# A change to a kernel

A Trainium2 kernel in raw Bass. Each change is traced through the code before it is run; then its result is given, and at the end why.

## The inputs

From the reference program:

~~~python
D_MODEL = 2048
BATCH = 1
SEQ = 256
DEPTH = 1
HEAD_DIM = 64
N_Q_HEADS = 16
N_KV_HEADS = 4
ATTN_WIDTH = N_Q_HEADS * HEAD_DIM
KV_WIDTH = N_KV_HEADS * HEAD_DIM
WINDOW = 128
BLOCK = 128
RWKV_HEAD = 64
N_RWKV_HEADS = 16
RWKV_WIDTH = N_RWKV_HEADS * RWKV_HEAD
DECAY_LORA = 64
AAA_LORA = 64
MV_LORA = 32
GATE_LORA = 160
RWKV_GN_EPS = 64e-5
ATTN_COLS = ATTN_WIDTH + 2 * KV_WIDTH
SHIFT_WIDTH = 3 * RWKV_WIDTH + DECAY_LORA + AAA_LORA + GATE_LORA
IN_WIDTH = ATTN_COLS + SHIFT_WIDTH + 2 * D_MODEL
N_GROUPS = 4
EXPERTS_PER_GROUP = 8
N_EXPERTS = N_GROUPS * EXPERTS_PER_GROUP
TOP_K = 2
EXPERT_HIDDEN = D_MODEL // 4
MOE_BLOCK = 128
NORM_EPS = 1e-5
kernel_name = "hybrid_swa_rwkv7_hmoe"
~~~

The reference program's inputs, by name, type and shape:

~~~text
x: float32 [1, 256, 2048]
attn_norm_w: float32 [1, 2048]
w_in: float32 [1, 2048, 8992]
shift_mix: float32 [1, 3360]
attn_sinks: float32 [1, 16]
rwkv_w0: float32 [1, 1024]
rwkv_w_up: float32 [1, 64, 1024]
rwkv_a0: float32 [1, 1024]
rwkv_a_up: float32 [1, 64, 1024]
rwkv_g_up: float32 [1, 160, 1024]
rwkv_k_k: float32 [1, 1024]
rwkv_k_a: float32 [1, 1024]
rwkv_r_k: float32 [1, 16, 64]
rwkv_ln_w: float32 [1, 1024]
rwkv_ln_b: float32 [1, 1024]
vres_down: float32 [0, 2048, 32]
vres_mix: float32 [0, 32]
vres_up: float32 [0, 32, 1024]
vres_v0: float32 [0, 1024]
w_branch_a: float32 [1, 1024, 2048]
w_branch_b: float32 [1, 1024, 2048]
w_out: float32 [1, 2048, 2048]
ffn_norm_w: float32 [1, 2048]
router_group_w: float32 [1, 2048, 4]
router_group_b: float32 [1, 4]
router_expert_w: float32 [1, 2048, 32]
router_expert_b: float32 [1, 32]
expert_w_gate: float32 [1, 32, 2048, 512]
expert_w_up: float32 [1, 32, 2048, 512]
expert_w_down: float32 [1, 32, 512, 2048]
final_norm_w: float32 [2048]
~~~

## The kernel

This version passes the check below. Parts that the changes do not touch are left out, as marked.

~~~python
import concourse.bass as bass
from concourse import mybir
from contextlib import ExitStack
F32 = mybir.dt.float32
F32R = mybir.dt.float32r
I32 = mybir.dt.int32
ALU = mybir.AluOpType
ACT = mybir.ActivationFunctionType
AX = mybir.AxisListType
P = 128
TOK = 256
TT = TOK // P
# ... lines 13 to 25 left out
CAP = 32
# ... lines 27 to 56 left out
def constants():
# ... lines 58 to 73 left out
    lv = [(t < x) & (t // (2 * b) == x // (2 * b)) & (t // b != x // b) for b in (1, 2, 4, 8, 16, 32)]
# ... lines 75 to 85 left out
def half_at(product, half):
    return len(HALF_PS) * half + HALF_PS.index(product) + 1
# ... lines 88 to 101 left out
def hybrid_layer(nc, a, out):
    with ExitStack() as ctx:
# ... lines 104 to 106 left out
        def S(name):
            if name not in sems:
                sems[name] = ctx.enter_context(nc.semaphore(name))
            return sems[name]
# ... lines 111 to 130 left out
        ps = ctx.enter_context(nc.psum_tensor("ps", [P, 8, 512], F32))
# ... lines 132 to 147 left out
        def C(name, n=None, at=0):
            w = dict(CONST_COLS)[name]
            return cst[:, CC[name] + at:CC[name] + at + (n or w)]
# ... lines 151 to 156 left out
        def rep(ap, n):
            return ap.unsqueeze(2).to_broadcast([ap.shape[0], ap.shape[1], n])
        def tile16(ap):
            return ap.unsqueeze(1).to_broadcast([P, 16, 64])
# ... lines 161 to 167 left out
        def U(i, n=1):
            return A(T0 + 1024 * i, 1024 * n)
# ... lines 170 to 247 left out
        NL = NQ + 6
        NG = NL + 2
# ... lines 250 to 269 left out
        def _(sp):
            def load(n, dst, src, turn=0, per=0):
                if per or n >= RING:
                    sp.wait_ge(S("chunk_used"), turn * per + (n - RING + 1))
# ... lines 274 to 303 left out
            for c in range(8):
                sp.wait_ge(S("chunk_used"), NM + 5 + c if c < 2 else NO + c - 1)
# ... lines 306 to 308 left out
                if 2 <= c < 6:
                    if c == 2:
                        sp.wait_ge(S("v_used"), UM)
                    if c == 4:
                        sp.wait_ge(S("chunk_used"), NO)
# ... lines 314 to 323 left out
            sp.wait_ge(S("chunk_used"), NE)
# ... lines 325 to 363 left out
        def _(pool):
# ... lines 365 to 374 left out
            for hh in range(HALVES):
                pool.wait_ge(S("lt_done"), hh + 1)
                for lv in range(1, 6):
                    if lv > 1:
                        pool.wait_ge(S("v1_ps"), 10 * hh + 2 * (lv - 1))
                    pool.tensor_tensor(U(6).rearrange("p (g x) -> p g x", g=16),
                                       U(8).rearrange("p (g x) -> p g x", g=16),
                                       tile16(C("lvlT", 64, 64 * lv)), ALU.mult).then_inc(S("ltm_done"), 1)
# ... lines 383 to 396 left out
        def _(pe):
# ... lines 398 to 491 left out
            def gate_mm(count):
                for m in range(gate_part[0], gate_part[0] + count):
                    tile, k = divmod(m, KT)
                    b, t = divmod(tile, TT)
                    n = NG + 2 * b + k // 8
                    if k == 0 and tile >= 2 * GD + 2:
                        pe.wait_ge(S("gate_out"), tile - 1)
                    if k % 8 == 0:
                        full(n)
                    last = mm(ps[:, 6 + tile % 2, :], hT[:, k, 128 * t:128 * t + 128], slot(n)[:, k % 8, :],
                              start=k == 0, stop=k == KT - 1)
                    if t and k % 8 == 7:
                        last.then_inc(S("chunk_used"), 1)
                    elif k == KT - 1:
                        last.then_inc(S("gate_ps"), 1)
                gate_part[0] += count
# ... lines 508 to 512 left out
            pe.wait_ge(S("gate_out"), 4)
            for u in range(4):
# ... lines 515 to 523 left out
                gate_mm((10, 10, 17, 17)[u])
                if u == 0:
                    pe.wait_ge(S("gate_out"), 2 * GD)
# ... lines 527 to 531 left out
                gate_mm((2, 2, 3, 3)[u])
# ... lines 533 to 540 left out
                gate_mm(1)
# ... lines 542 to 545 left out
            def across(cp, hp):
                return slice(64 * (cp ^ hp), 64 * (cp ^ hp) + 64)
# ... lines 548 to 551 left out
            for hh in range(HALVES):
# ... lines 553 to 562 left out
                for j in range(HJ):
# ... lines 564 to 566 left out
                    else:
                        wl = mm(ps[:, t, :], C("ones")[0:1, :], w0row[0:1, hc:hc + 512], start=False, stop=True)
# ... lines 569 to 572 left out
                gate_mm(1)
                pe.wait_ge(S("sg_done"), hh + 1)
                for j in range(HJ):
                    for t in range(TT):
                        for cp in range(2):
                            q = slice(64 * cp, 64 * cp + 64)
                            o = 256 * (j % 2) + 128 * t
                            last = mm(ps[:, 4 * (1 - cp) + j // 2, o:o + 128], U(4)[q, 512 * t + 128 * j:512 * t + 128 * j + 128],
                                      C("tri")[q].rearrange("p (w n) -> p w n", w=2)[:, :, 64 * cp:64 * cp + 64],
                                      start=True, stop=True)
                last.then_inc(S("half_ps"), 1)
                pe.wait_ge(S("sq_done"), hh + 1)
                pe.wait_ge(S("a_done"), hh + 1)
# ... lines 586 to 603 stand in the diff
                for cp, hp, ci, j in pairs:
                    r, q, c = slice(64 * hp, 64 * hp + 64), slice(64 * cp, 64 * cp + 64), 2 * ci + cp
                    last = mm(ps[q, hp, 256 * ci + 64 * j:256 * ci + 64 * j + 64], tk(AR[r, j, 0, :], c), tk(BT[r, j, :], c),
# ... lines 607 to 609 left out
                pe.wait_ge(S("bon_done"), hh + 1)
                for cp, hp, ci, j in pairs:
                    r, q, c = slice(64 * hp, 64 * hp + 64), slice(64 * cp, 64 * cp + 64), 2 * ci + cp
# ... lines 613 to 619 stand in the diff
                    r, q, c = slice(64 * hp, 64 * hp + 64), slice(64 * cp, 64 * cp + 64), 2 * ci + cp
                    last = mm(ps[q, 2 * hp + ci, 128 * j:128 * j + 128], tk(KTT[r, j, :], c),
                              AR[r, j, :, 64 * c:64 * c + 64], start=True, stop=True)
                last.then_inc(S("half_ps"), 1)
                for cp, hp, ci, j in pairs:
                    r = slice(64 * hp, 64 * hp + 64)
                    last = mm(ps[across(cp, hp), 4 + hp, 256 * ci + 64 * j:256 * ci + 64 * j + 64],
                              tk(AR[r, j, 0, :], 2 * ci + cp), C("ident")[r, 64 * hp:64 * hp + 64], start=True, stop=True)
                last.then_inc(S("half_ps"), 1)
                gate_mm(2)
                pe.wait_ge(S("mt_done"), hh + 1)
# ... lines 631 to 634 left out
                for cp, hp, ci, j in pairs:
                    q = slice(64 * cp, 64 * cp + 64)
# ... lines 637 to 645 left out
                for lv in range(1, 6):
                    pe.wait_ge(S("ltm_done"), 5 * hh + lv)
                    pe.wait_ge(S("x_done"), 10 * hh + 2 * lv)
                    for cp, hp, ci, j in pairs:
                        q = slice(64 * cp, 64 * cp + 64)
# ... lines 651 to 654 left out
                    gate_mm(2 if lv == 1 else 1)
                    if lv == 1:
                        pe.wait_ge(S("mv_done"), hh + 1)
                        pe.wait_ge(S("kt_done"), hh + 1)
                    pe.wait_ge(S("v1_done"), 10 * hh + 2 * lv)
                    pe.wait_ge(S("xt_done"), 12 * hh + 2 * lv)
                    if lv < 5:
                        for cp, hp, ci, j in pairs:
                            q, w = slice(64 * cp, 64 * cp + 64), across(cp, hp)
# ... lines 664 to 667 left out
                    for hp in range(2):
                        for cp, ci, j in quads:
                            w = across(cp, hp)
# ... lines 671 to 676 stand in the diff
                    q, w = slice(64 * cp, 64 * cp + 64), across(cp, hp)
                    last = mm(ps[q, 2 + 2 * hp + ci, 128 * j:128 * j + 128], blk(U(13), hp, ci, j)[w],
                              blk(MVA, hp, ci, j, 128)[w], start=True, stop=True)
                last.then_inc(S("half_ps"), 1)
                gate_mm(2)
# ... lines 682 to 686 left out
                for cp, hp, ci, j in pairs:
                    q, r, o = slice(64 * cp, 64 * cp + 64), slice(64 * hp, 64 * hp + 64), slice(256 * ci + 64 * j, 256 * ci + 64 * j + 64)
                    last = mm(ps[r, cp, o], nA(hp, ci, j)[q], blk(U(9), hp, ci, j)[q], start=True, stop=True)
                last.then_inc(S("half_ps"), 1)
                for cp, hp, ci, j in pairs:
# ... lines 692 to 702 stand in the diff
                    y = ps[across(cp, hp), hp, o]
                    mm(y, blk(U(11), hp, ci, j)[q], blk(U(7), hp, ci, j)[q], start=True, stop=False)
# ... lines 705 to 711 left out
                for c in (1, 2):
# ... lines 713 to 715 left out
                    for j in range(HJ):
                        for hp in range(2):
                            r = slice(64 * hp, 64 * hp + 64)
# ... lines 719 to 722 left out
                    gate_mm(1)
                pe.wait_ge(S("s_done"), 2 * hh + 2)
                for c in (1, 2, 3):
                    ci, cp = divmod(c, 2)
                    for j in range(HJ):
                        for hp in range(2):
                            r = slice(64 * hp, 64 * hp + 64)
# ... lines 730 to 736 stand in the diff
                    mm(o, g1w[:, hc + 128 * j:hc + 128 * j + 128], lz[:, 1, :], start=True, stop=False)
                    last = mm(o, g2w[0:32, hc + 128 * j:hc + 128 * j + 128], lz[0:32, 2, :], start=False, stop=True)
                last.then_inc(S("half_ps"), 1)
                pe.wait_ge(S("yn_done"), hh + 1)
                for j in range(HJ):
                    for ci in range(2):
# ... lines 743 to 750 stand in the diff
                    for n, k in enumerate(ks):
                        for p, (w, x) in enumerate(PRODUCTS):
# ... lines 753 to 814 left out
            AM = rs[:, 0:64].rearrange("p (a e) -> p a e", a=TT)
            mm(ps[:, 2, 0:32], C("upper"), AM[:, 0, :], start=True, stop=True)
            mm(ps[:, 3, 0:32], C("upper"), AM[:, 1, :], start=True, stop=False)
            mm(ps[:, 3, 0:32], C("ones"), AM[:, 0, :], start=False, stop=True).then_inc(S("pos_ps"), 1)
            mm(ps[:, 1, 0:32], C("ones"), AM[:, 0, :], start=True, stop=False)
            mm(ps[:, 1, 0:32], C("ones"), AM[:, 1, :], start=False, stop=True).then_inc(S("count_ps"), 1)
# ... lines 821 to 953 left out
        def _(act):
# ... lines 955 to 986 left out
            f(rstd[:, 2:4], rstd[:, 2:4], ACT.Sqrt).then_inc(S("rt_done"), 1)
# ... lines 988 to 1032 left out
            def gate_out():
                q = gate_tile[0]
                gate_tile[0] += 1
                b, t = divmod(q, 2)
                if b < GD:
                    act.wait_ge(S("w_used"), 4 + UZ + UQ + UL + 8 * b + 8)
                else:
                    act.wait_ge(*((S("chunk_used"), NG + 2 * b + 2) if t else (S("gate_ps"), b + 1 - GD)))
                if q >= 2:
                    act.wait_ge(S(f"gate_stored{t}"), 16 * b)
                f(gtmp[:, t, :], ps[:, GD_BANK[b] + t if b < GD else 6 + t, :], ACT.Sigmoid, scale=rstd[:, 4 + t:5 + t])\
                    .then_inc(S("gate_out"), 1)
                act.wait_ge(S("gate_out"), q + 1)
                act.dma_start(gate_d[:, t, 512 * b:512 * b + 512], gtmp[:, t, :]).then_inc(S(f"gate_stored{t}"), 16)
            for x in range(UX + LAG):
# ... lines 1048 to 1065 left out
                elif e >= UQ + UL and (e - UQ - UL) % 8 == 7:
                    if e == UQ + UL + 7:
                        act.wait_ge(S("z_done"), 4 + 27)
                    gate_out()
                    gate_out()
# ... lines 1071 to 1082 left out
            for u in range(4):
                n, hg = divmod(u, 2)
                w = 128 * (n + 1)
                if u:
                    gate_out()
# ... lines 1088 to 1090 left out
                if u == 3:
                    gate_out()
# ... lines 1093 to 1099 left out
            for hh in range(HALVES):
                act.wait_ge(S("half_ps"), half_at("wl", hh))
                f(U(4).rearrange("p (b n) -> p b n", b=2), ps[:, 0:2, :], ACT.Sigmoid).then_inc(S("sg_done"), 1)
                act.wait_ge(S("half_ps"), half_at("a", hh))
                for j in range(HJ):
                    last = f(U(5)[:, 256 * j:256 * j + 256], ps[:, 2 + j // 2, 256 * (j % 2):256 * (j % 2) + 256],
                             ACT.Sigmoid, bias=vec("a0", HJ * hh + j))
# ... lines 1107 to 1112 stand in the diff
                    for dst, w, sgn in ((8, 0, 1.0), (9, 0, -1.0), (10, 1, 1.0)):
# ... lines 1114 to 1121 stand in the diff
                def blocks(ap, w):
                    return ap.rearrange("p (h g x) -> p g h x", h=2, g=8, x=w)
                act.wait_ge(S("half_ps"), half_at("vtr", hh))
                byhead(blocks(U(7), 64), 2, "vt2_done")
                gate_out()
                act.wait_ge(S("half_ps"), half_at("at", hh))
                f(U(4, 2).rearrange("p (g x) -> p g x", g=16)[:, :, 64:128],
                  ps[:, 4:6, :].rearrange("p b (g x) -> p (b g) x", g=8), ACT.Copy).then_inc(S("at_done"), 1)
                act.wait_ge(S("half_ps"), half_at("bt", hh))
                byhead(blocks(U(2), 64), 0, "bt_done")
                act.wait_ge(S("half_ps"), half_at("kt", hh))
                byhead(blocks(U(3), 64), 4, "kt_done")
                act.wait_ge(S("half_ps"), half_at("mv", hh))
                f(U(4, 2).rearrange("p (g x) -> p g x", g=16)[:, :, 0:64],
                  ps[:, 2:4, :].rearrange("p b (g x) -> p (b g) x", g=8), ACT.Copy).then_inc(S("mv_done"), 1)
                for lv in range(1, 6):
                    for hp in range(2):
# ... lines 1139 to 1144 stand in the diff
                act.wait_ge(S("half_ps"), half_at("ua", hh))
                f(U(12, 2).rearrange("p (b n) -> p b n", b=4), ps[:, 2:6, :], ACT.Copy, scale=-1.0)\
                    .then_inc(S("ua_done"), 1)
                act.wait_ge(S("half_ps"), half_at("y0", hh))
                f(U(8).rearrange("p (b n) -> p b n", b=2), ps[:, 0:2, :], ACT.Copy).then_inc(S("y0_done"), 1)
                act.wait_ge(S("yc_done"), hh + 1)
                f(U(4), U(5), ACT.Square).then_inc(S("ysq_done"), 1)
                act.wait_ge(S("var_done"), hh + 1)
                f(gn[:, 1, :], gn[:, 1, :], ACT.Sqrt).then_inc(S("gsd_done"), 1)
                gate_out()
                if hh == 1:
                    f(m_hi[:, 8:16, :], attnT, ACT.Copy).then_inc(S("m_hi_done"), 1)
                    v_hi(0)
                    f(m_hi[:, 0:4, :], yT[:, 0:4, :], ACT.Copy).then_inc(S("m_hi_done"), 1)
                    v_hi(1)
                    v_hi(2)
            act.wait_ge(S("y_done"), HALVES)
            assert gate_tile[0] == 16
            f(m_hi[:, 4:8, :], yT[:, 4:8, :], ACT.Copy).then_inc(S("m_hi_done"), 1)
# ... lines 1164 to 1188 left out
            f(rstd[:, 2:4], rstd[:, 2:4], ACT.Sqrt).then_inc(S("rt_done"), 1)
# ... lines 1190 to 1197 left out
            f(rs[:, 400:408], rs[:, 400:408], ACT.Exp).then_inc(S("rt_ex"), 1)
            act.wait_ge(S("rt_in"), 2)
            f(rs[:, 408:410], rs[:, 408:410], ACT.Exp).then_inc(S("rt_ex"), 1)
            act.wait_ge(S("flag_set"), 1)
            over = act.value_load(flag[0:1, 0:1], min_val=0, max_val=1)
            def experts(g, last_group=False):
                for j in range(GE):
# ... lines 1205 to 1210 left out
                    if last_group and j == GE - 1:
                        f(rstd[:, 0:2], rstd[:, 0:2], ACT.Sqrt).then_inc(S("sqrt_ready"), 1)
# ... lines 1213 to 1218 left out
            def finish(turn):
                for n in range(8):
# ... lines 1221 to 1226 left out
                    if n in (4, 7):
                        t = n // 7
                        act.wait_ge(S("ms_done"), 3 + TT * turn + t)
                        f(rstd[:, 2 + t:3 + t], rstd[:, 2 + t:3 + t], ACT.Sqrt).then_inc(S("rt_done"), 1)
# ... lines 1231 to 1242 left out
        def _(dve):
            v = nc.vector
            st = Steps(S("dve_step"))
            def step(ins):
                st.on(ins)
                st.last(dve)
            def inv_rms(r, squared="ss_done", count=2):
# ... lines 1250 to 1252 left out
                v.tensor_scalar(rstd[:, 2:4], rstd[:, 0:2], 1.0 / D, NORM_EPS, ALU.mult, ALU.add).then_inc(S("ms_done"), 1)
# ... lines 1254 to 1258 left out
            def h_out(g):
                dve.wait_ge(S("xt_ps"), g + 1)
                v.tensor_tensor(hT[block(g)], ps[:, g, :].rearrange("p (k t) -> p k t", k=4),
                                rep(vec("anorm", 4 * BLOCKS[g][1], 4), 128), ALU.mult).then_inc(S("ht_done"), 1)
# ... lines 1263 to 1278 left out
            v.tensor_scalar(rstd[:, 2:4], rstd[:, 0:2], 1.0 / D, NORM_EPS, ALU.mult, ALU.add).then_inc(S("ms_done"), 1)
# ... lines 1280 to 1283 left out
            for t in range(TT):
                v.tensor_scalar(diag[:, t, :], C("ident"), rstd[:, 4 + t:5 + t], None, ALU.mult).then_inc(S("pro_dve"), 1)
# ... lines 1286 to 1288 left out
            v.tensor_scalar(omka[:, :], vec("k_a", 0, 8), -1.0, 1.0, ALU.mult, ALU.add).then_inc(S("pro_dve"), 1)
# ... lines 1290 to 1292 left out
            def z_add(e, i):
                c = 4 * (e // 8) + e % 4
                dve.wait_ge(S("z_rest"), i * 8 + (c + 1))
                v.tensor_tensor(zs[:, c % 4, :], ps[:, c, 0:TOK], zs[:, c % 4, :], ALU.add).then_inc(S("z_sum"), 1)
# ... lines 1297 to 1300 left out
            def z_mix(e, i):
# ... lines 1302 to 1304 left out
                v.scalar_tensor_tensor(out=z, in0=zs[:, c % 4, 0:TOK - 1],
                                       scalar=vecT[:, bass.ds(i * 8 + (VEC["mix"] + 3 + c), 1)],
                                       in1=z, op0=ALU.mult, op1=ALU.add).then_inc(S("z_done"), 1)
# ... lines 1308 to 1314 left out
            def z_lo(x, i):
# ... lines 1316 to 1319 left out
                if x % 4 == 3:
                    dve.wait_ge(S("w_lo"), i * 16 + (x + 1))
                    dve.sem_inc(S("chunk_used"), 1)
# ... lines 1323 to 1344 left out
            def qk_out(c):
                o = qT[:, c, :] if c < 8 else kTa[:, c - 8, :]
                dve.wait_ge(S("qk_rest"), c + 1)
                v.tensor_tensor(o, ps[:, c % 8, 0:TOK], o, ALU.add).then_inc(S("qk_sum"), 1)
# ... lines 1349 to 1354 left out
            def lora_mul(t):
                m = (128, 128, 32)[t]
                dve.wait_ge(S("z_rest"), 24 + t + 1)
                v.tensor_tensor(zs[0:m, t, :], ps[0:m, 4 + t, 0:TOK], zs[0:m, t, :], ALU.add).then_inc(S("z_sum"), 1)
                dve.wait_ge(S("z_sum"), 24 + t + 1)
                v.tensor_tensor(zs[0:m, t, :], zs[0:m, t, :], rbc[0:m, :], ALU.mult).then_inc(S("zs_done"), 1)
            def lora_mix(t):
                m = (128, 128, 32)[t]
                dve.wait_ge(S("za_done"), 24 + t + 1)
                v.scalar_tensor_tensor(out=lz[0:m, t, 1:TOK], in0=zs[0:m, t, 0:TOK - 1], scalar=vec("mix", t)[0:m],
                                       in1=lz[0:m, t, 1:TOK], op0=ALU.mult, op1=ALU.add).then_inc(S("z_done"), 1)
            for x in range(UX + LAG):
                if x < UX:
# ... lines 1368 to 1371 left out
                    if x % 4 == 3 and x < UQ or x in (UQ + 2, UQ + 5) or x >= UQ + UL and (x - UQ - UL) % 4 == 3:
                        dve.wait_ge(S("w_lo"), UZ + x + 1)
                        dve.sem_inc(S("chunk_used"), 1)
# ... lines 1375 to 1386 left out
            for u in range(4):
# ... lines 1388 to 1403 left out
                step(v.tensor_reduce(asum[:, :], probs[:, :, 0:w], AX.X, ALU.add))
                step(v.tensor_tensor(asum[:, :], asum[:, :], aes[:, :], ALU.add))
                step(v.reciprocal(asum[:, :], asum[:, :]))
                v.tensor_tensor(probs[:, :, 0:w], probs[:, :, 0:w], rep(asum[:, :], w), ALU.mult)\
                    .then_inc(S("pr_done"), 1)
            dve.wait_ge(S("pv_ps"), 4)
            def v_lo(y):
# ... lines 1411 to 1413 left out
                if y % 4 == 3:
                    dve.wait_ge(S("v_lo"), y + 1)
                    dve.sem_inc(S("chunk_used"), 1)
# ... lines 1417 to 1419 left out
            for hh in range(HALVES):
                def ch(ap):
                    return ap.rearrange("p (j t) -> p j t", j=HJ)
                def g16(ap):
                    return ap.rearrange("p (g x) -> p g x", g=16)
# ... lines 1425 to 1429 left out
                v.tensor_tensor(ch(U(6)), zk, rep(vec("k_k", c0, HJ), TOK), ALU.mult).then_inc(S("kkr_done"), 1)
                dve.wait_ge(S("a_done"), hh + 1)
                for j in range(HJ):
                    last = v.tensor_scalar(ch(U(12))[:, j, :], ch(U(5))[:, j, :], vec("k_a", c0 + j),
                                           omka[:, c0 + j:c0 + j + 1], ALU.mult, ALU.add)
# ... lines 1435 to 1438 left out
                v.tensor_tensor(ch(U(12)), ch(U(12)), rep(vec("r_k", c0, HJ), TOK), ALU.mult).then_inc(S("rk_done"), 1)
                dve.wait_ge(S("nrm_done"), hh + 1)
                step(v.tensor_scalar(U(11), U(11), 1e-12, None, ALU.max))
                step(v.reciprocal(U(11), U(11)))
# ... lines 1443 to 1452 left out
                dve.wait_ge(S("half_ps"), half_at("bon", hh))
                v.tensor_tensor(zr, ps[:, 4:6, :].rearrange("p b (j t) -> p (b j) t", j=2), zv, ALU.mult)\
                    .then_inc(S("bon_done"), 1)
                dve.wait_ge(S("half_ps"), half_at("l", hh))
                v.tensor_tensor(g16(U(12)), ps[:, 0:2, :].rearrange("p b (g x) -> p (b g) x", g=8), tile16(C("m1L")),
                                ALU.mult).then_inc(S("x0_done"), 1)
                dve.wait_ge(S("x0_done"), hh + 1)
                v.scalar_tensor_tensor(out=g16(U(12)), in0=g16(U(12)), scalar=-1.0, in1=tile16(C("eye")),
                                       op0=ALU.mult, op1=ALU.add).then_inc(S("x_done"), 2)
                dve.wait_ge(S("half_ps"), half_at("lt", hh))
                lt = ps[:, 2:6, :].rearrange("p b (g w x) -> p (b g) w x", g=4, w=2)
                v.tensor_tensor(g16(U(8)), lt[:, :, 0, :], tile16(C("mU")), ALU.mult)
# ... lines 1465 to 1470 stand in the diff
                    eye = C("eye")[q].unsqueeze(1).to_broadcast([q.stop - q.start, 8, 64])
# ... lines 1472 to 1481 stand in the diff
                            dve.wait_ge(S(ev), (8, 10)[w] * hh + 2 * (lv - 1) + hp + 1)
                            x = U(12 + w)[:, 512 * hp:512 * hp + 512]
                            if w:
                                dve.wait_ge(S("xt_done"), 12 * hh + 2 * (lv - 1) + hp + 1)
                            else:
                                dve.wait_ge(S("x_done"), 10 * hh + 2 * (lv - 1) + hp + 1)
                            v.tensor_tensor(x, x, ps[:, 2 + 2 * w + hp, :], ALU.subtract)\
                                .then_inc(S(("x_done", "xt_done")[w]), 1)
                dve.wait_ge(S("half_ps"), half_at("rb", hh))
                for cp in range(2):
                    for ci in range(2):
                        rt = AR[:, :, 1, 128 * ci + 64 * cp:128 * ci + 64 * cp + 64]
                        last = v.tensor_tensor(rt, rt, ps[:, cp, 256 * ci:256 * ci + 256].rearrange(
                            "p (j x) -> p j x", j=HJ), ALU.add)
                last.then_inc(S("rb_done"), 1)
                dve.wait_ge(S("half_ps"), half_at("g", hh))
                v.tensor_tensor(g16(U(10)), ps[:, 2:4, :].rearrange("p b (g x) -> p (b g) x", g=8), tile16(C("eye")),
                                ALU.add).then_inc(S("g_done"), 1)
                dve.wait_ge(S("half_ps"), half_at("f", hh))
                v.tensor_tensor(g16(U(14)), ps[:, 4:6, :].rearrange("p b (g x) -> p (b g) x", g=8),
                                rep(pend[:, :], 64), ALU.mult).then_inc(S("f_done"), 1)
                dve.wait_ge(S("f_done"), hh + 1)
                for c in (1, 2):
# ... lines 1505 to 1508 left out
                    step(v.tensor_tensor(s.rearrange("p (j x) -> p j x", j=HJ),
                                         ps[:, 4, 256 * (c - 1):256 * c].rearrange("p (j x) -> p j x", j=HJ),
                                         rep(pend[:, o:o + 4], 64), ALU.mult))
                    v.tensor_tensor(s, s, U(14)[:, 64 * o:64 * o + 256], ALU.add).then_inc(S("s_done"), 1)
                dve.wait_ge(S("half_ps"), half_at("yy", hh))
# ... lines 1514 to 1516 left out
                v.tensor_tensor(y2[:, :, 256:512], y2[:, :, 256:512], ps[:, 2:4, 256:512], ALU.add)
                for hp in range(2):
                    q = slice(64 - 64 * hp, 128 - 64 * hp)
                    last = v.tensor_tensor(y2[q, hp, 0:256], y2[q, hp, 0:256], ps[q, 2 + hp, 0:256], ALU.add)
                step(last)
                step(v.tensor_reduce(gn[:, 0, :], g16(Y), AX.X, ALU.add))
                step(v.tensor_scalar(gn[:, 0, :], gn[:, 0, :], 1.0 / HD, None, ALU.mult))
                v.tensor_tensor(g16(U(5)), g16(Y), rep(gn[:, 0, :], 64), ALU.subtract).then_inc(S("yc_done"), 1)
                dve.wait_ge(S("ysq_done"), hh + 1)
                step(v.tensor_reduce(gn[:, 1, :], g16(U(4)), AX.X, ALU.add))
                v.tensor_scalar(gn[:, 1, :], gn[:, 1, :], 1.0 / HD, GN_EPS, ALU.mult, ALU.add).then_inc(S("var_done"), 1)
                dve.wait_ge(S("gsd_done"), hh + 1)
                step(v.reciprocal(gn[:, 2, :], gn[:, 1, :]))
                for hp, cp in ((0, None), (1, 0), (1, 1)):
                    q = slice(0, P) if cp is None else slice(64 * cp, 64 * cp + 64)
                    w = slice(0, P) if cp is None else slice(64 - 64 * cp, 128 - 64 * cp)
                    last = v.tensor_tensor(U(4).rearrange("p (g h x) -> p g h x", g=8, h=2)[w, :, hp, :],
                                           U(5)[q, 512 * hp:512 * hp + 512].rearrange("p (g x) -> p g x", g=8),
                                           rep(gn[q, 2, 8 * hp:8 * hp + 8], 64), ALU.mult)
                last.then_inc(S("yn_done"), 1)
                if hh == 1:
                    m_rest(slice(8, 16), attnT, 1)
                    v_lo(0)
                dve.wait_ge(S("half_ps"), half_at("ynt", hh))
                for j in range(HJ):
                    last = v.tensor_scalar(ch(U(5))[:, j, :], ps[:, j // 2, 256 * (j % 2):256 * (j % 2) + 256],
                                           vec("ln_w", c0 + j), vec("ln_b", c0 + j), ALU.mult, ALU.add)
# ... lines 1544 to 1551 left out
                dve.wait_ge(S("half_ps"), half_at("gt", hh))
# ... lines 1553 to 1562 left out
            def gated(c):
# ... lines 1564 to 1570 left out
                if g:
                    dve.wait_ge(S("m1_done"), nb + 1)
                    dve.wait_ge(S("m2_done"), nb + 1)
                    v.tensor_tensor(gates[b][0], gates[b][0], gates[b][1], ALU.add).then_inc(S("mg_done"), 1)
            def x2(nb):
                dve.wait_ge(S("v_used"), UM + 8 * nb + 8)
                for t in range(TT):
                    xs = x_sb[:, t, 512 * nb:512 * nb + 512]
                    v.tensor_tensor(xs, xs, ps[:, OUT_BANK[nb] + t, :], ALU.add).then_inc(S("x2_done"), 1)
            for y in range(3, UM + UO):
# ... lines 1581 to 1586 left out
                if x == 4:
                    dve.wait_ge(S("rw_in"), 32)
                    v.tensor_tensor(rw, rw, rep(vec("fnk", 0, KT), 36), ALU.mult).then_inc(S("rw_scaled"), 1)
# ... lines 1590 to 1601 left out
            AM, WT, POS, WOV = R(0, 32), R(64, 32), R(128, 32), R(192, 32)
            LG, GX, EX = R(256, 36), R(400, 4), rs[:, 408:410]
            GP, GR, GOH = rs[:, 416:448].rearrange("p (a m n) -> p a m n", a=TT, m=4), R(448, 4), R(456, 4)
            TM, EL = rs[:, 464:528].rearrange("p (a e g) -> p a e g", a=TT, e=8), R(528, 8)
            EP, ER = rs[:, 544:672].rearrange("p (a m n) -> p a m n", a=TT, m=8), R(672, 8)
            O1, O2, W8 = R(688, 8), R(704, 8), R(720, 8)
            GM, GS, M1, M2, W1, W2 = (rs[:, 736 + 2 * i:738 + 2 * i] for i in range(6))
            CNT, TMP = rs[:, 748:749], R(752, 32)
            slots = C("slot")
            dve.wait_ge(S("lg_ps"), 1)
            for t in range(TT):
                last = v.scalar_tensor_tensor(out=LG[:, t, :], in0=ps[:, 2 + t, 0:36], scalar=rstd[:, 4 + t:5 + t],
                                              in1=rbias[:, :], op0=ALU.mult, op1=ALU.add)
            step(last)
            gl = LG[:, :, 0:4]
            def beaten(out, pairs_, x, n, tie):
                shape = [P, TT, n, n]
                step(v.tensor_tensor(pairs_, x.unsqueeze(2).to_broadcast(shape), x.unsqueeze(3).to_broadcast(shape), ALU.subtract))
                step(v.tensor_tensor(pairs_, pairs_, C(tie).rearrange("p (m n) -> p m n", m=n).unsqueeze(1).to_broadcast(shape),
                                     ALU.is_gt))
                step(v.tensor_reduce(out, pairs_, AX.X, ALU.add))
# ... lines 1623 to 1626 left out
            step(v.tensor_reduce(EL, TM, AX.X, ALU.add))
            beaten(ER, EP, EL, 8, "tie8")
            def spread(x):
                return x.unsqueeze(2).to_broadcast([P, TT, 4, 8])
            def grouped(x):
                return x.rearrange("p a (g e) -> p a g e", g=4)
            chosen = GOH.unsqueeze(3).to_broadcast([P, TT, 4, 8])
            for t in range(TT):
                last = v.scalar_tensor_tensor(out=grouped(AM)[:, t], in0=spread(ER)[:, t], scalar=1.5, in1=chosen[:, t],
                                              op0=ALU.is_lt, op1=ALU.mult)
            last.then_inc(S("picks"), 1)
            step(v.tensor_reduce(GM, gl, AX.X, ALU.max))
            v.tensor_tensor(GX, gl, rep(GM, 4), ALU.subtract).then_inc(S("rt_in"), 1)
            step(v.tensor_reduce(M1, EL, AX.X, ALU.max))
            step(v.tensor_scalar(O1, ER, 0.5, None, ALU.is_lt))
            step(v.tensor_scalar(O2, ER, 1.0, None, ALU.is_equal))
            step(v.tensor_tensor(W8, O2, EL, ALU.mult))
            step(v.tensor_reduce(M2, W8, AX.X, ALU.add))
            v.tensor_tensor(EX, M2, M1, ALU.subtract).then_inc(S("rt_in"), 1)
            dve.wait_ge(S("pos_ps"), 1)
            dve.wait_ge(S("picks"), 1)
            step(v.scalar_tensor_tensor(out=POS, in0=ps[:, 2:4, 0:32], scalar=1.0, in1=AM, op0=ALU.add, op1=ALU.mult))
            def one_hots(where):
                for t in range(TT):
                    o = OH[:, 128 * t:128 * t + 128].rearrange("p (j s) -> p j s", j=GE)
                    last = v.tensor_tensor(o, slots.unsqueeze(1).to_broadcast([P, GE, CAP]),
                                           rep(rs[:, where(128 + 32 * t)], CAP), ALU.is_equal)
                last.then_inc(S("oh_done"), 1)
            def weighted(where):
                for t in range(TT):
                    last = v.tensor_scalar(OHW[:, 128 * t:128 * t + 128].rearrange("p (n s) -> p n s", n=4),
                                           slots.unsqueeze(1).to_broadcast([P, 4, CAP]),
                                           rs[:, where(128 + 32 * t)], rs[:, where(64 + 32 * t)], ALU.is_equal, ALU.mult)
                last.then_inc(S("ohw_done"), 1)
            def gathered(q):
                v.tensor_tensor(XS[:, 4 * q:4 * q + 4, :], ps[:, 4 + q, :].rearrange("p (k s) -> p k s", k=4),
                                rep(vec("fnorm", 4 * q, 4), 128), ALU.mult).then_inc(S("xs_done"), 1)
            def added(t, banks, ev, quarters=range(4)):
                for nb in quarters:
                    xs = x_sb[:, t, 512 * nb:512 * nb + 512]
                    last = v.tensor_tensor(xs, xs, ps[:, banks[nb], :], ALU.add)
                    if ev == "tail_add":
                        last.then_inc(S(ev), 1)
                if ev != "tail_add":
                    last.then_inc(S(ev), 1)
            one_hots(lambda at: slice(at, at + GE))
# ... lines 1673 to 1697 stand in the diff
                        added(0, (4, 5, 6, 7), "adds_done")
                    dve.wait_ge(S("unit_used"), g * UPG + (3 * j + 2))
                    v.tensor_copy(UC, ps[:, 1, :]).then_inc(S("uc_done"), 1)
                    if not (first and j == 0):
                        dve.wait_ge(S("scatter_ps"), g * 8 + 2 * j)
                        added(1, (4, 5, 6, 7), "adds_done")
                    if j == 1 and not last_group:
                        one_hots(lambda at: bass.ds(g * GE + (at + GE), GE))
# ... lines 1706 to 1709 left out
                    if not (last_group and j == GE - 1):
                        weighted(lambda at: bass.ds(g * GE + (at + j + 1), 1))
# ... lines 1712 to 1715 left out
            def last_ms(turn, t):
# ... lines 1717 to 1719 left out
                step(v.tensor_reduce(rstd[:, t:t + 1], sspart[:, 4 * t:4 * t + 4], AX.X, ALU.add))
                v.tensor_scalar(rstd[:, 2 + t:3 + t], rstd[:, t:t + 1], 1.0 / D, NORM_EPS, ALU.mult, ALU.add).then_inc(S("ms_done"), 1)
            def last_rstd(turn, t):
                dve.wait_ge(S("rt_done"), 3 + TT * turn + t)
                step(v.reciprocal(rstd[:, 4 + t:5 + t], rstd[:, 2 + t:3 + t]))
            def last_scale(t, h):
                o = slice(1024 * h, 1024 * h + 1024)
# ... lines 1727 to 1744 left out
            with dve.If(over > 0):
                dve.wait_ge(S("fb_tp"), 1)
                dve.wait_ge(S("stored"), 32 * TT)
                for b in range(8):
                    t, kq = divmod(b, 4)
                    last = v.tensor_tensor(fhT[:, 4 * kq:4 * kq + 4, 128 * t:128 * t + 128],
                                           ps[:, b, :].rearrange("p (k t) -> p k t", k=4),
                                           rep(vec("fnorm", 4 * kq, 4), 128), ALU.mult)
                last.then_inc(S("fb_acc"), 1)
                with dve.Fori(0, NEXP) as e:
# ... lines 1755 to 1762 left out
                    for t in range(TT):
                        dve.wait_ge(S("fb_dn_ps"), e * 2 + (t + 2))
                        xs = x_sb[:, t, :].rearrange("p (b n) -> p b n", b=4)
                        v.scalar_tensor_tensor(out=xs, in0=ps[:, 4 * t:4 * t + 4, :],
                                               scalar=rs[:, bass.ds(e + (192 + 32 * t), 1)], in1=xs,
                                               op0=ALU.mult, op1=ALU.add).then_inc(S("fb_acc"), 1)
# ... lines 1769 to 1791 left out
~~~

## The check

Each version is built for the chip and then run in the instruction-level simulator with its race detector on. The run must end, and the outputs must be finite and agree with the reference within bounds. A version can fail by a data race, a semaphore race, a deadlock, NaN or inf, wrong values, a read of memory that it has not written, or a refusal by the build. The simulator fills memory that was never written with NaN and refuses most reads of bytes that still belong to an earlier tile.

## Change 1, to the kernel above

~~~diff
--- before.py
+++ after.py
@@ -586,18 +586,19 @@
                 for b in range(2):
                     last = mm(ps[:, 2 + b, :], C("blk"), U(7)[:, 512 * b:512 * b + 512], start=True, stop=True)
                 last.then_inc(S("half_ps"), 1)
-                gate_mm(4)
+                gate_mm(1)
                 pe.wait_ge(S("nrm_done"), hh + 1)
                 for ci in range(2):
                     for j in range(HJ):
                         last = tp(ps[:, 2 + ci, 128 * j:128 * j + 128], yT[:, HJ * hh + j, 128 * ci:128 * ci + 128])
                 last.then_inc(S("half_ps"), 1)
+                gate_mm(3)
                 pe.wait_ge(S("rk_done"), hh + 1)
                 pe.wait_ge(S("P_done"), hh + 1)
                 for b in range(2):
                     last = mm(ps[:, 4 + b, :], C("blk"), U(12)[:, 512 * b:512 * b + 512], start=True, stop=True)
                 last.then_inc(S("half_ps"), 1)
-                gate_mm(11)
+                gate_mm(10)
                 def tk(ap, c):
                     return ap[:, 64 * c:64 * c + 64]
                 pe.wait_ge(S("arbk"), hh + 1)
@@ -613,7 +614,7 @@
                     last = mm(ps[q, 2 + 2 * hp + ci, 128 * j:128 * j + 128], tk(BT[r, j, :], c),
                               AR[r, j, :, 64 * c:64 * c + 64], start=True, stop=True)
                 last.then_inc(S("half_ps"), 1)
-                gate_mm(6)
+                gate_mm(3)
                 pe.wait_ge(S("x0_done"), hh + 1)
                 pe.wait_ge(S("lt_done"), hh + 1)
                 for cp, hp, ci, j in pairs:
@@ -671,6 +672,8 @@
                             last = mm(ps[w, 4 + hp, 256 * ci + 64 * j:256 * ci + 64 * j + 64], blk(U(14), hp, ci, j)[w],
                                       blk(U(13), hp, ci, j)[w], start=True, stop=True)
                         last.then_inc(S("wt_ps"), 1)
+                    if 1 < lv < 4:
+                        gate_mm(1)
                 gate_mm(1)
                 pe.wait_ge(S("xt_done"), 12 * hh + 12)
                 for cp, hp, ci, j in pairs:
@@ -692,11 +695,13 @@
                     q, r, o = slice(64 * cp, 64 * cp + 64), slice(64 * hp, 64 * hp + 64), slice(256 * ci + 64 * j, 256 * ci + 64 * j + 64)
                     last = mm(ps[r, 2 + cp, o], nA(hp, ci, j)[q], blk(U(2), hp, ci, j)[q], start=True, stop=True)
                 last.then_inc(S("half_ps"), 1)
+                gate_mm(1)
                 for cp, hp, ci, j in pairs:
                     q, r, o = slice(64 * cp, 64 * cp + 64), slice(64 * hp, 64 * hp + 64), slice(256 * ci + 64 * j, 256 * ci + 64 * j + 64)
                     mm(ps[r, 4 + cp, o], blk(U(3), hp, ci, j)[q], blk(U(7), hp, ci, j)[q], start=True, stop=False)
                     last = mm(ps[r, 4 + cp, o], blk(U(2), hp, ci, j)[q], nU(hp, ci, j)[q], start=False, stop=True)
                 last.then_inc(S("half_ps"), 1)
+                gate_mm(1)
                 pe.wait_ge(S("rb_done"), hh + 1)
                 for cp, hp, ci, j in pairs:
                     q, o = slice(64 * cp, 64 * cp + 64), slice(256 * ci + 64 * j, 256 * ci + 64 * j + 64)
@@ -730,7 +735,7 @@
                             last = mm(ps[across(cp, hp), 2 + hp, 256 * ci + 64 * j:256 * ci + 64 * j + 64],
                                       tk(AR[r, j, 1, :], c), state(c, hp, j), start=True, stop=True)
                 last.then_inc(S("half_ps"), 1)
-                gate_mm(8)
+                gate_mm(6)
                 pe.wait_ge(S("y0_done"), hh + 1)
                 for j in range(HJ):
                     o = ps[:, 4 + j // 2, 256 * (j % 2):256 * (j % 2) + 256]
@@ -743,8 +748,7 @@
                         last = tp(ps[:, j // 2, 256 * (j % 2) + 128 * ci:256 * (j % 2) + 128 * ci + 128],
                                   U(4)[:, 512 * ci + 128 * j:512 * ci + 128 * j + 128])
                 last.then_inc(S("half_ps"), 1)
-                if hh == 0:
-                    gate_mm(6)
+                gate_mm(8 - 6 * hh)
             assert gate_part[0] == 16 * KT
             def late_unit(left, buf, bank, ks, start, stop):
                 for t in range(TT):
@@ -1107,6 +1111,8 @@
                 last.then_inc(S("a_done"), 1)
                 act.wait_ge(S("kkr_done"), hh + 1)
                 f(U(7), U(6), ACT.Square).then_inc(S("sq_done"), 1)
+                act.wait_ge(S("half_ps"), half_at("ks", hh))
+                f(U(11).rearrange("p (b n) -> p b n", b=2), ps[:, 2:4, :], ACT.Sqrt).then_inc(S("nrm_done"), 1)
                 act.wait_ge(S("half_ps"), half_at("cum", hh))
                 for cp in range(2):
                     cum = ps[:, 4 - 4 * cp:6 - 4 * cp, :].rearrange("p b (g w n) -> p (b g) w n", g=4, w=2)
@@ -1114,8 +1120,6 @@
                         last = f(U(dst).rearrange("p (g c n) -> p g c n", g=8, c=2)[:, :, cp, :], cum[:, :, w, :], ACT.Exp,
                                  scale=sgn * DECAY_C)
                 last.then_inc(S("P_done"), 1)
-                act.wait_ge(S("half_ps"), half_at("ks", hh))
-                f(U(11).rearrange("p (b n) -> p b n", b=2), ps[:, 2:4, :], ACT.Sqrt).then_inc(S("nrm_done"), 1)
                 def byhead(dst, banks, ev):
                     f(dst, ps[:, banks:banks + 2, :].rearrange("p b (j h x) -> p (b j) h x", j=4, h=2), ACT.Copy)\
                         .then_inc(S(ev), 1)
@@ -1139,6 +1143,8 @@
                         act.wait_ge(S("v1_ps"), 10 * hh + 2 * (lv - 1) + hp + 1)
                         if lv > 1:
                             act.wait_ge(S("wt_ps"), 10 * hh + 2 * (lv - 2) + hp + 1)
+                        else:
+                            act.wait_ge(S("xt_done"), 12 * hh + 2)
                         f(U(14)[:, 512 * hp:512 * hp + 512], ps[:, hp, :], ACT.Copy).then_inc(S("v1_done"), 1)
                     if lv == 3 - hh:
                         gate_out()
@@ -1465,6 +1471,10 @@
                 v.tensor_tensor(g16(U(9)), lt[:, :, 1, :], tile16(C("mUi")), ALU.mult).then_inc(S("lt_done"), 1)
                 dve.wait_ge(S("lt_done"), hh + 1)
                 step(v.tensor_tensor(g16(U(14)), g16(U(8)), tile16(C("lvlT", 64)), ALU.mult))
+                dve.wait_ge(S("half_ps"), half_at("mt", hh))
+                mt = ps[:, 0:4, :].rearrange("p b (g w x) -> p (b g) w x", g=4, w=2)
+                v.tensor_tensor(g16(U(10)), mt[:, :, 0, :], tile16(C("mU")), ALU.mult)
+                v.tensor_tensor(g16(U(11)), mt[:, :, 1, :], tile16(C("mUi")), ALU.mult).then_inc(S("mt_done"), 1)
                 for hp, cp in ((0, None), (1, 0), (1, 1)):
                     q = slice(0, P) if cp is None else slice(64 * cp, 64 * cp + 64)
                     w = slice(0, P) if cp is None else slice(64 - 64 * cp, 128 - 64 * cp)
@@ -1472,10 +1482,6 @@
                     last = v.scalar_tensor_tensor(out=g16(U(13))[w, 8 * hp:8 * hp + 8, :], in0=g16(U(14))[q, 8 * hp:8 * hp + 8, :],
                                                   scalar=-1.0, in1=eye, op0=ALU.mult, op1=ALU.add)
                 last.then_inc(S("xt_done"), 2)
-                dve.wait_ge(S("half_ps"), half_at("mt", hh))
-                mt = ps[:, 0:4, :].rearrange("p b (g w x) -> p (b g) w x", g=4, w=2)
-                v.tensor_tensor(g16(U(10)), mt[:, :, 0, :], tile16(C("mU")), ALU.mult)
-                v.tensor_tensor(g16(U(11)), mt[:, :, 1, :], tile16(C("mUi")), ALU.mult).then_inc(S("mt_done"), 1)
                 for lv in range(1, 6):
                     for w, ev in ((0, "w_ps"), (1, "wt_ps"))[lv == 5:]:
                         for hp in range(2):
@@ -1673,25 +1679,28 @@
             dve.wait_ge(S("count_ps"), 1)
             step(v.tensor_reduce(CNT, ps[:, 1, 0:32], AX.X, ALU.max))
             v.tensor_scalar(flag[0:1, 0:1], CNT[0:1], CAP + 0.5, None, ALU.is_ge).then_inc(S("flag_set"), 1)
-            dve.wait_ge(S("rt_ex"), 2)
-            step(v.tensor_reduce(GS, GX, AX.X, ALU.add))
-            step(v.tensor_scalar(W1, EX, 1.0, None, ALU.add))
-            step(v.tensor_tensor(W1, W1, GS, ALU.mult))
-            step(v.reciprocal(W1, W1))
-            step(v.tensor_tensor(W2, EX, W1, ALU.mult))
-            step(v.tensor_tensor(O1, O1, rep(W1, 8), ALU.mult))
-            step(v.tensor_tensor(O2, O2, rep(W2, 8), ALU.mult))
-            step(v.tensor_tensor(W8, O1, O2, ALU.add))
-            step(v.tensor_tensor(grouped(WT), spread(W8), chosen, ALU.mult))
-            step(v.tensor_scalar(TMP, POS, CAP + 0.5, None, ALU.is_ge))
-            step(v.tensor_tensor(WOV, TMP, WT, ALU.mult))
-            weighted(lambda at: slice(at, at + 1))
+            def picked_weights():
+                dve.wait_ge(S("rt_ex"), 2)
+                step(v.tensor_reduce(GS, GX, AX.X, ALU.add))
+                step(v.tensor_scalar(W1, EX, 1.0, None, ALU.add))
+                step(v.tensor_tensor(W1, W1, GS, ALU.mult))
+                step(v.reciprocal(W1, W1))
+                step(v.tensor_tensor(W2, EX, W1, ALU.mult))
+                step(v.tensor_tensor(O1, O1, rep(W1, 8), ALU.mult))
+                step(v.tensor_tensor(O2, O2, rep(W2, 8), ALU.mult))
+                step(v.tensor_tensor(W8, O1, O2, ALU.add))
+                step(v.tensor_tensor(grouped(WT), spread(W8), chosen, ALU.mult))
+                step(v.tensor_scalar(TMP, POS, CAP + 0.5, None, ALU.is_ge))
+                step(v.tensor_tensor(WOV, TMP, WT, ALU.mult))
+                weighted(lambda at: slice(at, at + 1))
             dve.wait_ge(S("flag_set"), 1)
             over = dve.value_load(flag[0:1, 0:1], min_val=0, max_val=1)
             def experts(g, first, last_group):
                 for q in range(4):
                     dve.wait_ge(S("gather_ps"), g * 4 + (q + 1))
                     gathered(q)
+                if first:
+                    picked_weights()
                 for j in range(GE):
                     if not (first and j == 0):
                         dve.wait_ge(S("scatter_ps"), g * 8 + (2 * j - 1))
~~~

### Trace

1. The hunks in order.
 - PE after "ks": gate count 4 becomes 1, and 3 move behind the `yT` transposes; 11 becomes 10 after "bon".
 - PE before `x0_done`: 6 becomes 3.
 - PE level loop: one extra gate matmul at the end of lv 2 and lv 3.
 - PE after the "rb"/"g"/"f" groups: two single gate matmuls are added.
 - PE after "yy": 8 becomes 6; after "ynt": 6 for hh 0 only becomes `8 - 6 * hh`.
 - ACT: the Sqrt of banks 2-3 into `U(11)` (`nrm_done`) moves before the Exp block (`P_done`).
 - ACT lv 1: new wait on `xt_done`, `12 * hh + 2`.
 - DVE: the two `mt` products (banks 0-3 into `U(10)`, `U(11)`) move before the `U(13)` build.
 - DVE: the routing weights become `picked_weights()`, called after the first group's `gathered`.

2. Do the gate totals still meet `assert gate_part[0] == 16 * KT`? Changed terms before: hh 0 has 4+11+6+8+6 = 35, hh 1 has 29. After: 1+3+10+3+2+1+1+6 = 27, plus 8 or 2, giving 35 and 29. The total is unchanged, so the assertion holds.

3. Where does the gate stream start? KT is 16 (2048/128), so there are 256 matmuls. Printed calls in the u loop: 10+2+1, 10+2+1, 17+3+1, 17+3+1 = 68. The old half hh 0: 1+4+11+6+2+(2+1+1+1+1)+1+2+(1+1)+8+6 = 49; hh 1: 43. In all 160, which is 256-96, so the stream starts at tile 6, GD = 3 and no omitted line holds another call. ACT agrees: two `gate_out()` per early block for three blocks gives 6, four in the u loop, three per half gives 16, matching `assert gate_tile[0] == 16`.

4. Sqrt before Exp. The Sqrt reads banks 2-3, written by the "ks" matmuls, which PE issues after waiting on `sq_done`. ACT increments `sq_done` just before the new wait, so no cycle arises. PE writes banks 2-3 again only after `nrm_done`. The Exp inputs are banks 0-1 and 4-5, and PE writes bank 4 again after `P_done`. "ks" follows "cum" on PE, so both waits are met. Closed by those waits.

5. `mt` before `U(13)`. The products overwrite `U(10)` and `U(11)` and read `ps[:, 0:4, :]` after `half_at("mt")`. The same PE order holds: "mt" needs `lt_done`-era inputs and not `xt_done` in the printed lines. `U(14)` was stepped before this, and `U(13)` reads it unchanged. PE's next wait is `mt_done`, now earlier.

6. The new `xt_done` wait on ACT guards `U(14)`, which ACT overwrites at lv 1 while the `U(13)` build reads it. `xt_done` gets 2 from the DVE build, which depends on "mt" and not on `v1_done`. It is met, and per half the count is 2 plus 10 from levels, 12 in all. That closes the overwrite.

7. Is the gate stream far enough along when ACT calls `gate_out()` inside the level loop? With offset counted from tile 6, tile q is finished when the count reaches 16*(q-5). In hh 0 the calls are q = 10 after "vtr", q = 11 at `lv == 3 - hh`, i.e. lv 3, and q = 12 near the end. Tile 11 has b = 5, t = 1, so ACT waits `S("chunk_used"), NG + 2 * b + 2`, which PE increments at k = 15 of that tile. The count must reach 96.

8. Old counts in hh 0: 68, +1 = 69, +4 = 73, +11 = 84, +6 = 90, +2 = 92; lv 1: 94; lv 2: 95; lv 3: 96. So lv 3's own `gate_mm` finished tile 11 before PE waited on `v1_done`, and the old kernel just met it.

9. New counts in hh 0: 69, +1 = 70, +3 = 73, +10 = 83, +3 = 86, +2 = 88. lv 1: 90. lv 2: 91, then the extra one: 92. lv 3: 93, extra: 94. lv 4: 95. The matmul that takes the count to 96 is lv 5's.
 q = 10 needs 80, reached in the 10 after "bon", so that call is met. PE's own tile starts are met: tile 11 needs `gate_out` 10, which the u loop gave.

10. What happens at lv 3 on ACT? It copies both halves, so `v1_done` stands at 6, then enters `gate_out()` and waits for tile 11. PE gets past `v1_done >= 6`, issues lv 3's products, the extra gate matmul, lv 4's products and `gate_mm(1)`, and stops at `pe.wait_ge(S("v1_done"), 10 * hh + 2 * lv)` with the value 8. The lv 4 copies that would raise it come after `gate_out()` on ACT, whose queue is strict FIFO by the Trainium skill's tensor engine page. PE matmuls start and complete in program order there, so lv 5's gate matmul cannot run ahead. ACT waits for count 96, PE stands at 95 waiting for ACT.

11. Can another increment satisfy ACT's wait? `chunk_used` is also raised by DVE in `z_lo`, the `x` loop and `v_lo`. The first two lie before the halves; `v_lo(0)` has `y % 4 == 0` and raises nothing, and comes in hh 1. None helps in hh 0.

12. hh 1 for completeness: 117+1+1+3+10+3+2 = 137; lv 1: 139; lv 2: 140 and 141; lv 3: 142. ACT at lv 2 needs tile 14, count 144. That would stall as well.

13. `picked_weights` after `gathered`: `rt_ex` comes from ACT before `flag_set`'s wait there, and the first `weighted` still precedes the `ohw_done` users in the printed text; the matching PE waits are left out. It is reached only after the halves.

14. Weighing: the memory moves close by their waits, the totals balance, but the redistribution leaves tile 11 one matmul short when ACT demands it. This cycle between PE and ACT is met on every schedule, in the first half. The forecast is a deadlock.

Verdict before the run: it deadlocks (chance of passing: 4 in 100).

### Result

The version deadlocked.

~~~text
DeadlockException: Deadlock detected!
simulate(): machine quiescent with 10 timeline(s) still parked — deadlock:
  Core 0: PE waits for ACT, ACT waits for PE.
  The program has branches, so an instruction said to be still to come may never run.
  Core 0: PE is stuck at I-2468 (EventSemaphore, just before kernel.py:665): v1_done (Sem178) is 6 and must be >= 8. ACT I-6916 (Activation, kernel.py:1148) would add 1, but comes 4 instructions after I-6910, where ACT is stuck; 13 more instructions would add to it.
  Core 0: ACT is stuck at I-6910 (EventSemaphore, just before kernel.py:1047): chunk_used (Sem107) is 31 and must be >= 32. PE I-2567 (Matmult, kernel.py:501) would add 1, but comes 98 instructions after I-2468, where PE is stuck; 20 more instructions would add to it.
  Core 0: PL is stuck at I-390 (TensorTensor, kernel.py:380): lt_done (Sem128) is 1 and must be >= 2. DVE I-8342 (TensorTensor, kernel.py:1471) would add 1, but comes 69 instructions after I-8237, where DVE is stuck.
  Core 0: SP is stuck at I-147 (DMACopy, kernel.py:274): chunk_used (Sem107) is 31 and must be >= 32. PE I-2567 (Matmult, kernel.py:501) would add 1, but comes 98 instructions after I-2468, where PE is stuck; 20 more
~~~

## Trying a fix

Step 10 found this: PE's v1_done 6 needs 8, ACT's chunk_used 31 needs 32; the SP line is cut. Step 12 found hh 1's equal. `if lv == 3 - hh:` must move one level later, where counts reach 96 and 144, keeping the gate spread.

~~~diff
--- before.py
+++ after.py
@@ -1147,5 +1147,5 @@
                             act.wait_ge(S("xt_done"), 12 * hh + 2)
                         f(U(14)[:, 512 * hp:512 * hp + 512], ps[:, hp, :], ACT.Copy).then_inc(S("v1_done"), 1)
-                    if lv == 3 - hh:
+                    if lv == 4 - hh:
                         gate_out()
                 act.wait_ge(S("half_ps"), half_at("ua", hh))
~~~

With lv 4 copied in hh 0, PE passes 8 and lv 5's gate matmul makes 96. With lv 3 copied in hh 1, PE adds 143, then 144 at lv 4. Both come before PE's next `v1_done` wait. Tile 13 needs `gate_out` 12 only at count 112, after the levels; tile 15 needs 14, given after "vtr". The last call gets 160 after "ynt". Left-out PE waits around `picked_weights` remain the risk. Chance of passing: 85 in 100.

The patched version passed the check.

The run confirms that the program ends with right values, including `hh` 1 and the moved `picked_weights()`, which the deadlock had kept from running; the patched version was not run on a chip. The patch cures the fault and keeps every hunk of the change. It gives up only the earlier place of one `gate_out()` per half. Two more gate matmuls before the levels, taken from the later `gate_mm(6)`, would also do (not run).

## Why change 1 failed

An in-order stream must not wait for work that the other stream does only after a wait on the first one's later instructions. The rule follows from the in-order queues; the Trainium skill's page on hangs names unsatisfiable semaphore waits as a cause, so a chip would hang likewise. Before the change, the `gate_mm` of the very level that calls `gate_out()` finished the tile, at count 144 in `hh` 1.

The trace in hindsight. The forecast was right. Steps 9 and 10 decided it, and the message bears them out. Step 12's second stall also recounts, but the failing run stopped in the first half, so it was not seen; the patched version reaches 144 at lv 4's `gate_mm`, before that level's `v1_done` wait. Step 3 rested on left-out lines, inferring GD = 3 and the start at tile 6 from the assertion; ACT's 16 tiles and the message agree. The failing run had not reached step 13's move or the second half; the patched version keeps the moves of steps 5 and 13 and passed with them.

To carry over. When filler matmuls are redistributed along a PE queue, recount the running total at each point where another engine waits for a filler tile, not just the final total, and check that PE reaches it before any wait of its own that depends, directly or through a third engine, on that engine's later work.
